# A change to a kernel

A Trainium2 kernel in raw Bass. Each change is traced through the code before it is run; then its result is given, and at the end why.

## The inputs

From the reference program:

~~~python
D_MODEL = 1024
BATCH = 1
SEQ = 256
DEPTH = 1
DEC_BATCH = 8
DEC_SEQ = 4
PAST_LEN = 2048
PAGE_SIZE = 128
SSM_WIDTH = D_MODEL // 2
SSM_GROUP = 16
SSM_GROUPS = SSM_WIDTH // SSM_GROUP
SSM_STATE = 64
DT_MIN = 0.001
DT_MAX = 0.1
ATT_WIDTH = D_MODEL // 2
ATT_HEADS = 4
V_DIM = ATT_WIDTH // ATT_HEADS
HEAD_DIM = V_DIM // 2
QK_DIM = 2 * HEAD_DIM
IN_COLS = SSM_WIDTH + 3 * ATT_WIDTH
ROPE_THETA = 10000.0
Q_BLOCK = 128
NEG_INF = -1e30
N_EXPERTS = 32
TOP_K = 4
D_EXPERT = D_MODEL
SWIGLU_LIMIT = 7.0
SWIGLU_ALPHA = 1.702
MOE_BLOCK = 128
NORM_EPS = 1e-6
kernel_name = 'hybrid_s5_diffattn_moe_step'
~~~

The reference program's inputs, by name, type and shape:

~~~text
x_prompt: float32 [1, 256, 1024]
x_sample: float32 [8, 4, 1024]
cache_k: float32 [1, 160, 128, 4, 128]
cache_v: float32 [1, 160, 128, 4, 128]
state_ssm_re: float32 [1, 8, 32, 64]
state_ssm_im: float32 [1, 8, 32, 64]
page_table: int32 [8, 16]
norm_mix_g: float32 [1, 1024]
w_in: float32 [1, 1024, 2048]
ssm_lambda_re: float32 [1, 32, 64]
ssm_lambda_im: float32 [1, 32, 64]
ssm_log_dt: float32 [1, 32]
ssm_b_re: float32 [1, 32, 64, 16]
ssm_b_im: float32 [1, 32, 64, 16]
ssm_c_re: float32 [1, 32, 16, 64]
ssm_c_im: float32 [1, 32, 16, 64]
ssm_d: float32 [1, 32, 16]
ssm_w_glu: float32 [1, 512, 512]
ssm_b_glu: float32 [1, 512]
lambda_q1: float32 [1, 64]
lambda_k1: float32 [1, 64]
lambda_q2: float32 [1, 64]
lambda_k2: float32 [1, 64]
attn_subln_g: float32 [1, 128]
w_branch_ssm: float32 [1, 512, 1024]
w_branch_attn: float32 [1, 512, 1024]
w_gate: float32 [1, 1024, 2048]
b_gate: float32 [1, 2048]
w_out: float32 [1, 1024, 1024]
norm_ffn_g: float32 [1, 1024]
w_router: float32 [1, 1024, 32]
b_router: float32 [1, 32]
w_gate_up: float32 [1, 32, 1024, 2048]
b_gate_up: float32 [1, 32, 2048]
w_down: float32 [1, 32, 1024, 1024]
b_down: float32 [1, 32, 1024]
norm_final_g: float32 [1024]
~~~

## The kernel

This version passes the check below. Parts that the changes do not touch are left out, as marked.

~~~python
import math
from contextlib import ExitStack
import numpy as np
import concourse.bass as bass
from concourse import mybir
ALU = mybir.AluOpType
ACT = mybir.ActivationFunctionType
AX = mybir.AxisListType
F32 = mybir.dt.float32
I32 = mybir.dt.int32
U32 = mybir.dt.uint32
ds = bass.ds
P = 128
D = 1024
KD = D // P
SEQ = 256
NB = 8
NS = 4
NSMP = NB * NS
T = SEQ + NSMP
TILES = [(0, 128), (128, 128), (256, 32)]
PAST = 2048
PAGE = 128
NPG = PAST // PAGE
H = 4
DV = 128
HD = 64
QC = 2 * NS
G, GH, SP_ = 32, 16, 64
NJ = G * SP_ // P
NCT = 4
W5 = SEQ + NB * (NS + 1)
NE = 32
TOPK = 4
CAP = 64
NOVER = 17
NJOB = NE + NOVER
LIMIT = 7.0
ALPHA = 1.702
EPS = 1e-6
LAM_INIT = 0.8 - 0.6 * math.exp(0.0)
RND = 12582912.0
SCALE = HD ** -0.5
NEG = -1e30
NSLOT = 12
CONST_COLS = {}
# ... lines 47 to 52 left out
NCONST = _at
def constants():
    c = np.zeros((P, NCONST), np.float32)
    def put(name, a):
        o, n = CONST_COLS[name]
        c[:a.shape[0], o:o + n] = a.reshape(a.shape[0], n)
# ... lines 59 to 62 left out
    pos = np.concatenate([np.arange(SEQ), np.tile(PAST + np.arange(NS), NB)]).astype(np.float32)
# ... lines 64 to 71 left out
    put("tau", np.broadcast_to(np.concatenate([np.arange(1, SEQ + 1), np.tile(np.arange(NS + 1), NB)]), (P, W5)))
# ... lines 73 to 91 left out
RING = [(f"w_in{k}", k, 1, 1) for k in range(8)]
# ... lines 93 to 102 left out
NRAW, NSPLIT = 6, 3
RAW0 = NSLOT - NRAW
POOL_CHUNKS = (3, 7, 11)
def chunk_raw(i):
    return RAW0 + i % NRAW
def chunk_loaded(q, i):
    return (q * 2 + (i // NRAW - (i % NRAW < 4))) * 16 + (_loads[chunk_raw(i)] + 16)
def chunk_used(q, i):
    return q * 12 + (i - 3)
def chunk_low(q, i):
    pool = i in POOL_CHUNKS
    mine = [k for k in range(12) if (k in POOL_CHUNKS) == pool]
    return pool, q * len(mine) + (mine.index(i) + 1 - sum(k < 4 for k in mine))
def loaded_at(name, i=0):
    return LOAD0[name] + 16 * NDMA[name] + i * (16 * NDMA[name])
def free_at(name, i=0):
    return USE0[name] + i
def numbered(stages):
    at, out = 0, {}
    for name, n in stages:
        out[name] = at
        at += n
    return out
ACT_JOB = numbered([("u", 4), ("z0", 8)] + [q for ct in range(4) for q in (
    [(f"gate{ct}", 4)] + [(f"z{ct + 1}", 8)] * (ct < 3))] + [("wT", 8), ("glu", 4), ("end", 0)])
DVE_JOB = numbered([("hT", 5), ("vec", 1), ("prm", 1), ("x0", 1), ("qkv", 9), ("B", 8), ("C", 2), ("y", 4), ("fin", 1),
                    ("qk", 6), ("s", 8), ("oS", 1), ("oT", 3), ("bs", 8), ("ba", 8), ("out", 6), ("h2T", 5), ("lg", 3),
                    ("pos", 3), ("cnt", 1), ("end", 0)])
def build(nc, A):
    with ExitStack() as ctx:
        def sb(name, shape, dt=F32):
            return ctx.enter_context(nc.sbuf_tensor(name, shape, dt))
        def sem(name):
            return ctx.enter_context(nc.semaphore(name))
        psum = ctx.enter_context(nc.psum_tensor("psum", [P, 8, 512], F32))
        def base():
            return (nc.sbuf_base + 31) // 32 * 32
# ... lines 140 to 142 left out
        arena = sb("arena", [P, 25568])
        def rounded(name, byte, shape):
            return nc.alloc_sbuf_tensor_at(name, shape, mybir.dt.float32r, offset=byte)
        cst = sb("cst", [P, NCONST])
        ydram = nc.dram_tensor("expert_rows", (NJOB * CAP, D), F32, kind="Internal").ap()
        def C(name, n=P):
            o, w = CONST_COLS[name]
            return cst[0:n, o:o + w]
        ident, ones = C("ident"), C("ones")
        def at(off, *dims, n=P):
            size = math.prod(dims)
            v = arena[0:n, off:off + size]
            if len(dims) == 1:
                return v
            names = [f"d{i}" for i in range(len(dims))]
            return v.rearrange(f"p ({' '.join(names)}) -> p {' '.join(names)}", **dict(zip(names, dims)))
# ... lines 159 to 201 left out
        E = at(I0 + 5632, NPG, H * QC)
# ... lines 203 to 220 left out
        R = I0 + 6144
# ... lines 222 to 302 left out
        e_sel, e_bg, e_bd, e_gath, e_xg, e_xh, e_xs = (sem("selection_ready"), sem("gate_bias_row_ready"), sem("down_bias_row_ready"),
                                                             sem("rows_selected"), sem("rows_copied"),
                                                             sem("x_high"), sem("x_split_ready"))
        e_guL, e_sum, e_g, e_u, e_sig, e_m, e_act, e_turn, e_ah, e_as = (
            sem("gate_up_low_copied"), sem("gate_up_summed"), sem("gate_clamped"), sem("up_clamped"), sem("sigmoid_done"),
            sem("gate_times_sigmoid"), sem("activation_ready"), sem("rows_turned"), sem("act_high"), sem("act_split_ready"))
        e_extra = sem("extra_job_done")
        e_yL, e_y, e_out = sem("down_low_copied"), sem("rows_summed"), sem("rows_written")
        c_hi, c_lov, c_lop, c_free = sem("chunk_high"), sem("chunk_low_by_vector"), sem("chunk_low_by_gpsimd"), sem("chunk_used")
        block = ctx.enter_context(nc.Block())
        def slot(name):
            return ring[:, SLOT[name], :]
        def wait_loaded(eng, name, i=0):
            eng.wait_ge(loaded[SLOT[name]], loaded_at(name, i))
# ... lines 317 to 322 left out
        def wait_low(eng, q, i):
            pool, n = chunk_low(q, i)
            eng.wait_ge(c_lop if pool else c_lov, n)
        def extra_jobs(eng):
            eng.wait_ge(s_route, 1)
            return eng.value_load(jobi[0:1, 2 * NOVER:2 * NOVER + 1], min_val=0, max_val=NOVER)
# ... lines 329 to 332 left out
            def load(name, src, dst=None):
                if free_at(name):
                    sp.wait_ge(freed[SLOT[name]], free_at(name))
                sp.dma_start(slot(name) if dst is None else dst, src).then_inc(loaded[SLOT[name]], 16)
# ... lines 337 to 342 left out
            def pages_of(kind, cache, b):
                for s in range(4):
                    name = f"{kind}{s}"
                    sp.wait_ge(freed[SLOT[name]], free_at(name, b))
                    for j in range(4):
                        page = sp.value_load(pages[0:1, ds(b * NPG + (4 * s + j), 1)], min_val=0, max_val=159)
                        sp.dma_start(ring[:, SLOT[name], j * 512:(j + 1) * 512],
                                     cache[ds(page, 1), :, :].rearrange("o p n -> p (o n)")).then_inc(loaded[SLOT[name]], 16)
# ... lines 351 to 368 left out
            def chunk(q, i, e):
                s = chunk_raw(i)
                qq, ii = (q, i - NRAW) if i >= NRAW else (q - 1, i + NRAW)
                wait_low(sp, qq, ii)
                if i < 8:
                    sp.dma_start(ring[:, s, :], wgu[ds(e, 1), i, :, :].rearrange("o p n -> p (o n)")).then_inc(loaded[s], 16)
                else:
                    sp.dma_start(ring[:, s, :].rearrange("p (k n) -> p k n", k=2),
                                 wdn[ds(e, 1), i - 8, :, :, :].rearrange("o p k n -> p (o k) n")).then_inc(loaded[s], 16)
            def first_chunk(c):
                s = chunk_raw(c + 4)
                if c < NRAW:
                    sp.wait_ge(freed[s], _uses[s])
                else:
                    wait_low(sp, 0, c + 4 - NRAW)
                sp.dma_start(ring[:, s, :], wgu[0, c, :, :]).then_inc(loaded[s], 16)
# ... lines 385 to 411 left out
        def _(act):
            n_step = [0]
            def step(ins):
                n_step[0] += 1
                ins.then_inc(as_, 1)
                act.wait_ge(as_, n_step[0])
# ... lines 418 to 431 left out
                (bin_[:, 1], A["ssm_b_im"][0].rearrange("(j a) p h -> (a p) j h", a=2)),
            ]
            for i, name in enumerate(["ssm_c_re", "ssm_c_im"]):
                src = A[name][0].rearrange("(c g) h p -> (g h) c p", c=NCT)
                for a in range(2):
                    small.append((cdup[:, i, :, a * 64:(a + 1) * 64], src))
            for i, name in enumerate(["lambda_q1", "lambda_k1", "lambda_q2", "lambda_k2"]):
                small.append((lamv[:, i, :], A[name][0].partition_broadcast(P)))
            for dst, src in small:
                act.dma_start(dst, src).then_inc(s_par, 16)
            n_small = len(small)
            assert n_small == 19
            act.wait_ge(s_x, 48)
            act.wait_ge(ps, 2)
            def rms(t, n, dump, done):
                step(nc.scalar.activation(dump[0:n, :], x[0:n, t, :], ACT.Square, accum_out=sc[0:n, t:t + 1]))
                nc.scalar.activation(sc[0:n, t:t + 1], sc[0:n, t:t + 1], ACT.Sqrt, scale=1.0 / D, bias=epsc[0:n, :]).then_inc(done, 1)
            for t, (t0, n) in enumerate(TILES):
                rms(t, n, normj, s_ssq)
            act.wait_ge(s_par, 16 * n_small)
            nc.scalar.activation(logdt[:, 2:4], logdt[:, 0:2], ACT.Exp).then_inc(s_dt, 1)
            act.wait_ge(s_lre, 1)
            nc.scalar.activation(prm[:, 0, :], pw[:, 1, :], ACT.Exp).then_inc(s_mag, 1)
            act.wait_ge(s_lamd, 1)
            nc.scalar.activation(sc[:, 8:10], sc[:, 6:8], ACT.Exp).then_inc(s_lame, 1)
            act.wait_ge(s_fr, 1)
            nc.scalar.activation(pw[:, 4, :], prm[:, 1, :], ACT.Sin, scale=2 * math.pi * (1 - 2e-7))
            step(nc.scalar.activation(pw[:, 5, :], prm[:, 1, :], ACT.Abs))
            nc.scalar.activation(pw[:, 6, :], pw[:, 5, :], ACT.Sin, bias=halfpi[0:16, :], scale=-2 * math.pi * (1 - 2e-7)
                                 ).then_inc(s_trig, 1)
            def job(i):
                act.wait_ge(act_full, i + 1)
                return psum[:, i % 4, :]
            def tables(ct):
                act.wait_ge(s_angT, ct + 1)
                nc.scalar.activation(sinT[:, :, :], cosT[:, :, :], ACT.Sin, scale=2 * math.pi * (1 - 2e-7))
                step(nc.scalar.activation(cosT[:, :, :], cosT[:, :, :], ACT.Abs))
                nc.scalar.activation(cosT[:, :, :], cosT[:, :, :], ACT.Sin, bias=halfpi[:, :],
                                     scale=-2 * math.pi * (1 - 2e-7)).then_inc(s_tabT, 1)
            for i in range(4):
                nc.scalar.activation(uT[:, i, :], job(ACT_JOB["u"] + i)[:, 0:T], ACT.Copy).then_inc(act_done, 1)
            act.wait_ge(s_prm, 1)
            def inputs(ct):
                if ct:
                    act.wait_ge(s_zfree, ct)
                for jj in range(4):
                    for c, z in enumerate((zr, zi)):
                        pz = job(ACT_JOB[f"z{ct}"] + 2 * jj + c)
                        nc.scalar.activation(z[:, jj, 0:SEQ], pz[:, 0:SEQ], ACT.Copy)
                        nc.scalar.activation(z[:, jj, SEQ:W5].rearrange("p (b s) -> p b s", s=NS + 1)[:, :, 1:],
                                             pz[:, SEQ:T].rearrange("p (b s) -> p b s", s=NS), ACT.Copy).then_inc(act_done, 1)
            tables(0)
            inputs(0)
            for ct in range(NCT):
                for i in range(4 * ct, 4 * ct + 4):
                    nc.scalar.activation(gates[:, i, :], job(ACT_JOB[f"gate{ct}"] + i % 4)[:, 0:T], ACT.Sigmoid,
                                         bias=vecT[:, 8 + i:9 + i]).then_inc(act_done, 1)
                if ct + 1 < NCT:
                    inputs(ct + 1)
                    tables(ct + 1)
            act.wait_ge(s_kvtok, 1)
            kvo = [(A["o_k_prompt"], A["o_k_sample"], qk[:, 1]), (A["o_v_prompt"], A["o_v_sample"], vt)]
            for o_p, o_s, src in kvo:
                op = o_p[0, 0].rearrange("s h d -> s (h d)")
                for t in range(2):
                    act.dma_start(op[t * 128:(t + 1) * 128, :], src[:, t, :]).then_inc(s_kvout, 16)
                act.dma_start(o_s[0].rearrange("b s h d -> (b s) (h d)"), src[0:NSMP, 2, :]).then_inc(s_kvout, 16)
            act.wait_ge(s_fin, 1)
            for c, (o_p, o_s) in enumerate([(A["o_re_prompt"], A["o_re_sample"]), (A["o_im_prompt"], A["o_im_sample"])]):
                act.dma_start(o_p[0, 0].rearrange("(j a) p -> j (a p)", a=2), frow[0:NJ, c, :]).then_inc(s_out, 16)
                act.dma_start(o_s[0].rearrange("b (j a) p -> (b j) (a p)", a=2), frow[:, 2 + c, :]).then_inc(s_out, 16)
            act.wait_ge(s_s5, 1)
            late = [(gvec, A["norm_ffn_g"][0].partition_broadcast(P)),
                    (wr, A["w_router"][0].rearrange("(k p) n -> p k n", p=P)),
                    (brt, A["b_router"][0].partition_broadcast(P)),
                    (subg, A["attn_subln_g"][0].partition_broadcast(P))]
            for dst, src in late:
                act.dma_start(dst, src).then_inc(s_late, 16)
            nc.scalar.activation(yT[:, :, :], yT[:, :, :], ACT.Gelu_apprx_tanh).then_inc(s_gelu, 1)
            def p_exp(n):
                act.wait_ge(s_nb, n + 1)
                w = 128 * (n // 4 + 1)
                for c in range(2):
                    ins = nc.scalar.activation(pE[:, n % 2, c, 0:w], pS[:, n % 2, c, 0:w], ACT.Exp, scale=SCALE,
                                               bias=st4[:, n % 2, c:c + 1], accum_out=st4[:, n % 2, 2 + c:3 + c])
                step(ins)
                nc.scalar.activation(sc[:, 14:15], C("ones")[:, 0:1], ACT.Copy).then_inc(s_pexp, 1)
            p_exp(0)
            for n in range(8):
                if n + 1 < 8:
                    p_exp(n + 1)
                w = 128 * (n // 4 + 1)
                nc.scalar.activation(pWT[:, n % 2, 0:w // 128, :],
                                     job(ACT_JOB["wT"] + n)[:, 0:w].rearrange("p (k q) -> p k q", q=P),
                                     ACT.Copy).then_inc(act_done, 1)
            def keys(i, lo, hi):
                for pg in range(lo, hi):
                    act.wait_ge(s_ktr, i * NPG + (pg + 1))
                    nc.scalar.activation(kt[:, pg % 4, :], psum[:, pg % 4, :], ACT.Copy).then_inc(s_ktev, 1)
            def exps(i):
                act.wait_ge(s_sh, i + 1)
                nc.scalar.activation(En[:, :], sn[:, :], ACT.Exp, scale=SCALE)
                nc.scalar.activation(E[:, :, :], s_sb[:, :, :], ACT.Exp, scale=SCALE).then_inc(s_ex, 1)
            def head_rms(t, n):
                act.wait_ge(s_hsum, t + 1)
                nc.scalar.activation(st4[0:n, 2, :], st4[0:n, 0, :], ACT.Sqrt, scale=1.0 / DV, bias=epsc[0:n, :]).then_inc(s_hrms, 1)
            for t in range(2):
                head_rms(t, 128)
            keys(0, 0, NPG)
            with act.Fori(1, NB) as i:
                keys(i, 0, 9)
                exps(i - 1)
                keys(i, 9, NPG)
            exps(NB - 1)
            head_rms(2, NSMP)
            act.wait_ge(s_kvout, 96)
            act.wait_ge(dve_done, DVE_JOB["s"])
            for t, (t0, n) in enumerate(TILES):
                act.dma_start(x[0:n, t, :], xin[t]).then_inc(s_xagain, 16)
            for i in range(4):
                nc.scalar.activation(sg[:, i, :], job(ACT_JOB["glu"] + i)[:, 0:T], ACT.Sigmoid,
                                     bias=vecT[:, 24 + i:25 + i]).then_inc(act_done, 1)
            for t, (t0, n) in enumerate(TILES):
                act.wait_ge(s_xres, t + 1)
                rms(t, n, junk, s_ssq2)
            for t, (t0, n) in enumerate(TILES):
                act.wait_ge(s_h2, t + 1)
                nc.scalar.activation(h2s[0:n, 0, t, :], h2[0:n, t, :], ACT.Copy).then_inc(s_h2h, 1)
            act.wait_ge(s_h2, 3)
            act.dma_start(gvec, A["norm_final_g"].partition_broadcast(P)).then_inc(s_gfin, 16)
            act.wait_ge(dve_done, DVE_JOB["lg"])
            act.wait_ge(s_h2s, 3)
            for half in range(2):
                act.dma_start(braw[32 * half:32 * half + 32, 0:2 * D], A["b_gate_up"][0]).then_inc(s_bias, 16)
                act.dma_start(braw[32 * half:32 * half + 32, 2 * D:3 * D], A["b_down"][0]).then_inc(s_bias, 16)
            for t, (t0, n) in enumerate(TILES):
                act.wait_ge(s_nmx, t + 1)
                step(nc.scalar.activation(gk[0:n, t, :], mx8[0:n, t, 0:TOPK], ACT.Exp, bias=nmx[0:n, t, :],
                                          accum_out=gsum[0:n, t, :]))
                nc.scalar.activation(sc[:, 14:15], C("ones")[:, 0:1], ACT.Copy).then_inc(s_gexp, 1)
            def high(q, i):
                act.wait_ge(loaded[chunk_raw(i)], chunk_loaded(q, i))
                if not (isinstance(q, int) and q * 12 + i < 4 + NSPLIT):
                    act.wait_ge(c_free, q * 12 + (i - 3 - NSPLIT))
                nc.scalar.activation(whi[:, i % NSPLIT, :], ring[:, chunk_raw(i), :], ACT.Copy).then_inc(c_hi, 1)
            def copy_gu(q, i):
                act.wait_ge(c_free, chunk_used(q, i))
                nc.scalar.activation(guL.rearrange("p (b n) -> p b n", b=4), psum[CAP:P, 0:4, :], ACT.Copy).then_inc(e_guL, 1)
            def sigm(j):
                act.wait_ge(e_g, j + 1)
                nc.scalar.activation(sig, gg, ACT.Sigmoid, scale=ALPHA).then_inc(e_sig, 1)
            def copy_x(j, shift=0):
                act.wait_ge(e_gath, j + (1 + shift))
                nc.scalar.activation(xa[0:CAP, :].rearrange("p (b n) -> p b n", b=2), psum[0:CAP, 6:8, :], ACT.Copy).then_inc(e_xg, 1)
            def high_x(turn):
                act.wait_ge(e_turn, turn)
                nc.scalar.activation(xs_[:, :, 0:CAP], turned_x, ACT.Copy).then_inc(e_xh, 1)
            def high_a(turn):
                act.wait_ge(e_turn, turn)
                nc.scalar.activation(as2[:, :, 0:CAP], turned_a, ACT.Copy).then_inc(e_ah, 1)
            def copy_y(q, i):
                act.wait_ge(c_free, chunk_used(q, i))
                nc.scalar.activation(yL.rearrange("p (b n) -> p b n", b=2), psum[CAP:P, 4:6, :], ACT.Copy).then_inc(e_yL, 1)
            act.wait_ge(s_mg, 1)
            act.wait_ge(dve_done, DVE_JOB["h2T"])
            for c in range(NSPLIT):
                high(0, 4 + c)
            copy_x(0)
            high_x(1)
            high(0, 4 + NSPLIT)
            copy_x(1)
            for c in range(NSPLIT + 1, 8):
                high(0, 4 + c)
            copy_gu(0, 11)
            high_x(2)
            high(1, 0)
            sigm(0)
            high(1, 1)
            with act.Fori(1, NE) as j:
                high(j, 2)
                high(j, 3)
                copy_x(j + 1)
                for i in (4, 5, 6):
                    high(j, i)
                high_a(j + 2)
                for i in (7, 8, 9):
                    high(j, i)
                copy_gu(j, 7)
                act.wait_ge(e_as, j)
                high_x(j + 2)
                high(j, 10)
                sigm(j)
                high(j, 11)
                high(j + 1, 0)
                high(j + 1, 1)
                copy_y(j, 11)
            high_a(NE + 2)
            for i in (2, 3):
                high(NE, i)
            copy_y(NE, 3)
            extra = extra_jobs(act)
            with act.Fori(0, NOVER) as o:
                with act.If(extra > o):
                    j = act.snap(o + NE)
                    copy_x(j, 1)
                    turn = act.snap(o * 2 + (NE + 3))
                    high_x(turn)
                    for c in range(12):
                        if c == 10:
                            copy_gu(o + NE, 11)
                            sigm(j)
                            high_a(turn + 1)
                        i = (c + 4) % 12
                        high(o + (NE + (c + 4) // 12), i)
                    copy_y(o + (NE + 1), 3)
                with act.Else():
                    act.wait_ge(s_route, 1)
            for t, (t0, n) in enumerate(TILES):
                act.wait_ge(s_comb, t + 1)
                rms(t, n, junk, s_ssq2)
            outs = [A["o_y_prompt"][0, 0:128, :], A["o_y_prompt"][0, 128:256, :], A["o_y_sample"].rearrange("b s d -> (b s) d")]
            for t, (t0, n) in enumerate(TILES):
                act.wait_ge(s_ynorm, t + 1)
                act.dma_start(outs[t], x[0:n, t, :]).then_inc(s_out, 16)
            act.wait_ge(s_kvout, 96)
            act.wait_ge(s_out, 16 * 7)
        @block.gpsimd
        def _(pool):
            pool.memset(halfpi[:, :], math.pi / 2).then_inc(ps, 1)
            pool.memset(epsc[:, :], EPS).then_inc(ps, 1)
            pool.memset(zeros, 0.0).then_inc(ps, 1)
            pool.wait_ge(ps, 3)
            pool.dma_start(ydram[NE * CAP:, :].rearrange("(p a) n -> p a n", p=64),
                           zeros.unsqueeze(1).to_broadcast([64, NOVER, D])).then_inc(s_zero, 16)
            pool.wait_ge(s_zero, 16)
            def low(q, i):
                pool.wait_ge(c_hi, q * 12 + (i - 3))
                nc.gpsimd.tensor_tensor(wlo[:, i % NSPLIT, :], ring[:, chunk_raw(i), :], whi[:, i % NSPLIT, :],
                                        ALU.subtract).then_inc(c_lop, 1)
            def rows_out(j):
                pool.wait_ge(e_y, j + 1)
                pool.dma_start(ydram[ds(j * CAP, CAP), :], yS).then_inc(e_out, 16)
            for i in POOL_CHUNKS:
                if i >= 4:
                    low(0, i)
            with pool.Fori(1, NE) as j:
                for i in POOL_CHUNKS:
                    low(j, i)
                rows_out(j - 1)
            for i in POOL_CHUNKS:
                if i < 4:
                    low(NE, i)
            rows_out(NE - 1)
            extra = extra_jobs(pool)
            with pool.Fori(0, NOVER) as o:
                with pool.If(extra > o):
                    for c in range(12):
                        if (c + 4) % 12 in POOL_CHUNKS:
                            low(o + (NE + (c + 4) // 12), (c + 4) % 12)
                    rows_out(o + NE)
                    pool.wait_ge(e_out, o * 16 + 16 * (NE + 1))
                    pool.sem_inc(e_extra, 1)
                with pool.Else():
                    pool.sem_inc(e_extra, 1)
            pool.wait_ge(e_out, 16 * NE)
            pool.wait_ge(e_extra, NOVER)
            for t, (t0, n) in enumerate(TILES):
                for k in range(TOPK):
                    pool.indirect_dma_start(ycomb[0:n, t, k, :], None, ydram,
                                            bass.IndirectOffsetOnAxis(rowi[0:n, t, k:k + 1], 0),
                                            bounds_check=NJOB * CAP - 1).then_inc(s_gath[t], 16)
        @block.tensor
        def _(pe):
            na, nd = [0], [0]
            def abank():
                i = na[0]
                na[0] += 1
                if i >= 4:
                    pe.wait_ge(act_done, i - 3)
                return psum[:, i % 4, :]
            def dbank():
                i = nd[0]
                nd[0] += 1
                if i >= 3:
                    pe.wait_ge(dve_done, i - 2)
                return psum[:, 4 + i % 3, :]
            def mm(out, a, b, start, stop):
                return nc.tensor.matmul(out, lhsT=a, rhs=b, start=start, stop=stop, skip_group_check=True)
            def tr(out, in_, n=P):
                return nc.tensor.transpose(out, in_, ident[0:n, 0:n])
            pe.wait_ge(s_const, 16)
            for t, (t0, n) in enumerate(TILES):
                pe.wait_ge(s_xn, t + 1)
                for half in range(2 if n == 128 else 1):
                    b = dbank()
                    ks = range(4 * half, 4 * half + 4) if n == 128 else range(8)
                    for i, k in enumerate(ks):
                        last = tr(b[:, i * n:(i + 1) * n], x[0:n, t, k * P:(k + 1) * P], n)
                    last.then_inc(dve_full, 1)
            pe.wait_ge(s_par, 16 * 19)
            tr(dbank()[:, 0:32], rows[0:32, :], 32).then_inc(dve_full, 1)
            pe.wait_ge(s_prm, 1)
            b = dbank()
            for i in range(4):
                last = tr(b[:, i * 16:(i + 1) * 16], prm[:, i, :], 16)
            last.then_inc(dve_full, 1)
            b = dbank()
            for i in range(2):
                last = tr(b[:, i * P:(i + 1) * P], x0rows[:, i, :])
            last.then_inc(dve_full, 1)
            pe.wait_ge(dve_done, DVE_JOB["prm"])
            for k in range(8):
                wait_loaded(pe, f"w_in{k}")
            for i in range(4):
                b = abank()
                for k in range(KD):
                    last = mm(b[:, 0:T], slot(f"w_in{k}")[:, i * P:(i + 1) * P], hT[:, k, :], k == 0, k == KD - 1)
                last.then_inc(act_full, 1)
            for t, (t0, n) in enumerate(TILES):
                for c in range(3):
                    b = dbank()
                    for k in range(KD):
                        last = mm(b[0:n, :], hT[:, k, t0:t0 + n], slot(f"w_in{k}")[:, 512 * (c + 1):512 * (c + 2)],
                                  k == 0, k == KD - 1)
                        if t == 2 and c == 2 and k < KD - 1:
                            last.then_inc(freed[SLOT[f"w_in{k}"]], 1)
                    last.then_inc(dve_full, 1)
            pe.wait_ge(dve_full, nd[0])
            pe.sem_inc(freed[SLOT["w_in7"]], 1)
            for c in range(2):
                for q in range(4):
                    b = dbank()
                    pe.wait_ge(s_Bpad, 1)
                    for i in range(4):
                        last = tr(b[:, i * P:(i + 1) * P], (padr, padi)[c][:, 4 * q + i, :])
                    last.then_inc(dve_full, 1)
            for c in range(2):
                b = dbank()
                for i in range(4):
                    last = tr(b[:, i * P:(i + 1) * P], cdup[:, c, i, :])
                last.then_inc(dve_full, 1)
            pe.wait_ge(act_done, ACT_JOB["z0"])
            pe.wait_ge(dve_done, DVE_JOB["C"])
            def s5_in(ct):
                for j in range(4 * ct, 4 * ct + 4):
                    for c in range(2):
                        mm(abank()[:, 0:T], bbT[:, c, j, :], uT[:, ct, :], True, True).then_inc(act_full, 1)
            def s5_out(ct):
                b = dbank()
                pe.wait_ge(s_xT5, ct + 1)
                for jj in range(4):
                    j = 4 * ct + jj
                    mm(b[:, 0:W5], padr[:, j, :], t1[:, jj, :], jj == 0, False)
                    last = mm(b[:, 0:W5], padi[:, j, :], t3[:, jj, :], False, jj == 3)
                last.then_inc(dve_full, 1)
            s5_in(0)
            for k in range(8):
                wait_loaded(pe, f"w_gate{k}")
            for i in range(16):
                b = abank()
                for k in range(KD):
                    last = mm(b[:, 0:T], slot(f"w_gate{k}")[:, i * P:(i + 1) * P], hT[:, k, :], k == 0, k == KD - 1)
                    if i == 15 and k < KD - 1:
                        last.then_inc(freed[SLOT[f"w_gate{k}"]], 1)
                last.then_inc(act_full, 1)
                if i % 4 == 3:
                    ct = i // 4
                    if ct + 1 < NCT:
                        s5_in(ct + 1)
                    if ct + 1 == NCT:
                        n_gate = na[0]
                    s5_out(ct)
            pe.wait_ge(act_full, n_gate)
            pe.sem_inc(freed[SLOT["w_gate7"]], 1)
            pe.wait_ge(dve_done, DVE_JOB["fin"])
            b = dbank()
            for c in range(2):
                tr(b[0:NJ, c * P:(c + 1) * P], finp[:, c, :])
            for c in range(2):
                last = tr(b[:, (2 + c) * P:(3 + c) * P], fins[:, c].rearrange("p b j -> p (b j)"))
            last.then_inc(dve_full, 1)
# ... lines 813 to 818 left out
            def p_scores(n):
                i, h = divmod(n, 4)
                b = dbank()
                w = 128 * (i + 1)
                for c in range(2):
                    last = mm(b[:, c * w:(c + 1) * w], qz[:, h, c, i * P:(i + 1) * P], kT[:, h, 0:w], True, True)
                last.then_inc(dve_full, 1)
# ... lines 826 to 843 left out
            def keys_turn(i, pg):
                if pg % 4 == 0:
                    pe.wait_ge(loaded[SLOT[f"K{pg // 4}"]], loaded_at(f"K{pg // 4}", i))
                for h in range(H):
                    last = tr(psum[:, pg % 4, h * P:(h + 1) * P], ring[:, SLOT[f"K{pg // 4}"], (pg % 4) * 512 + h * P:(pg % 4) * 512 + (h + 1) * P])
                last.then_inc(s_ktr, 1)
            def scores(i, pg):
                if pg == 0:
                    pe.wait_ge(s_qb, i + 1)
                pe.wait_ge(s_ktev, i * NPG + (pg + 1))
                for h in range(H):
                    last = mm(psum[:, 4, pg * 32 + h * QC:pg * 32 + (h + 1) * QC], kt[:, pg % 4, h * P:(h + 1) * P], qb[:, h, :], True, True)
                if pg % 4 == 3:
                    last.then_inc(freed[SLOT[f"K{pg // 4}"]], 1)
            def new_scores():
                for h in range(H):
                    last = mm(psum[0:NSMP, 5, h * QC:(h + 1) * QC], kT[:, h, SEQ:T], qb[:, h, :], True, True)
                last.then_inc(s_sc, 1)
            def max_turn(j):
                pe.wait_ge(s_do, j)
                pe.wait_ge(s_mx, j + 1)
                tr(psum[0:32, 6, 0:128], mx[:, :])
                tr(psum[0:32, 6, 128:160], sn[:, :], 32).then_inc(s_mxT, 1)
            def max_bcast(j):
                pe.wait_ge(s_diag, j + 1)
                mm(psum[:, 6, 160:192], ones[0:32, :], diag[:, :], True, True).then_inc(s_mb, 1)
            def denominators(j):
                pe.wait_ge(s_Es, j + 1)
                mm(psum[:, 6, 192:224], ones[:, :], Es[:, :], True, False)
                mm(psum[:, 6, 192:224], ones[0:32, :], En[:, :], False, True).then_inc(s_den, 1)
            def values(j):
                for pg in range(NPG):
                    if pg % 4 == 0:
                        pe.wait_ge(loaded[SLOT[f"V{pg // 4}"]], loaded_at(f"V{pg // 4}", j))
                    for h in range(H):
                        last = mm(psum[:, 7, h * QC:(h + 1) * QC], ring[:, SLOT[f"V{pg // 4}"], (pg % 4) * 512 + h * P:(pg % 4) * 512 + (h + 1) * P],
                                  E[:, pg, h * QC:(h + 1) * QC], pg == 0 and h == 0, False)
                    if pg % 4 == 3:
                        last.then_inc(freed[SLOT[f"V{pg // 4}"]], 1)
                for h in range(H):
                    last = mm(psum[:, 7, h * QC:(h + 1) * QC], vt[0:NSMP, 2, h * P:(h + 1) * P], En[:, h * QC:(h + 1) * QC], False, True)
                last.then_inc(s_dpv, 1)
# ... lines 886 to 987 left out
            def select(j, shift=0):
                pe.wait_ge(e_sel, j + (1 + 2 * shift))
                for t, (t0, n) in enumerate(TILES):
                    for p in range(2):
                        for half in range(2):
                            last = mm(psum[0:CAP, 6 + half, :], sel[0:n, t, :], h2s[0:n, p, t, half * 512:(half + 1) * 512],
                                      t == 0 and p == 0, t == 2 and p == 1)
                last.then_inc(e_gath, 1)
            def turn(j, shift=0):
                pe.wait_ge(e_xg, j + (1 + shift))
                for k in range(KD):
                    last = tr(turned[:, k, :], xa[:, k * P:(k + 1) * P])
                last.then_inc(e_turn, 1)
            def products(q, i, out, stat, steps, end=False):
                wait_low(pe, q, i)
                for r in range(steps):
                    for p, w in enumerate((whi, wlo)):
                        for b in range(4 // steps):
                            last = mm(psum[:, out + b, :], stat[:, r, :],
                                      w[:, i % NSPLIT, (r * (4 // steps) + b) * 512:(r * (4 // steps) + b + 1) * 512],
                                      False, end and r == steps - 1 and p == 1)
                last.then_inc(c_free, 1)
# ... lines 1010 to 1024 left out
            def down(j, chunks):
                pe.wait_ge(e_as, j + 1)
                pe.wait_ge(e_bd, j + 1)
                pe.wait_ge(e_y, j)
                for b in range(2):
                    mm(psum[:, 4 + b, :], bsd[:, :], bias_s[:, (4 + b) * 512:(5 + b) * 512], True, False)
                for k, (q, i) in enumerate(chunks):
                    products(q, i, 4, as2[:, 2 * k:2 * k + 2, :], 2, k == 3)
# ... lines 1033 to 1058 left out
        def _(v):
            n_step, n_bank = [0], [0]
            def step(ins):
                n_step[0] += 1
                ins.then_inc(vs, 1)
                v.wait_ge(vs, n_step[0])
            def job(stage, i):
                assert DVE_JOB[stage] + i == n_bank[0], (stage, i, n_bank[0])
                v.wait_ge(dve_full, n_bank[0] + 1)
                b = psum[:, 4 + n_bank[0] % 3, :]
                n_bank[0] += 1
                return b
            TT, TS, STT, CP = nc.vector.tensor_tensor, nc.vector.tensor_scalar, nc.vector.scalar_tensor_tensor, nc.vector.tensor_copy
            def bc(ap, axis, shape):
                return ap.unsqueeze(axis).to_broadcast(shape)
            def inverse(out, in_):
                step(nc.vector.reciprocal(out, in_))
# ... lines 1076 to 1179 left out
            for ct in range(NCT):
                J = slice(4 * ct, 4 * ct + 4)
# ... lines 1182 to 1201 left out
                def flat(a):
                    return a.rearrange("p j w -> p (j w)")
# ... lines 1204 to 1240 left out
            def p_first(n):
                w = 128 * (n // 4 + 1)
                b = job("s", n)[:, 0:2 * w].rearrange("p (c k) -> p c k", c=2)
                m = C("causal")[:, 256 - w:256].unsqueeze(1).to_broadcast([P, 2, w])
                step(TT(pS[:, n % 2, :, 0:w], b, m, ALU.add))
                v.sem_inc(dve_done, 1)
                step(nc.vector.tensor_reduce(st4[:, n % 2, 0:2], pS[:, n % 2, :, 0:w], AX.X, ALU.max))
                step(TS(st4[:, n % 2, 0:2], st4[:, n % 2, 0:2], -SCALE, None, ALU.mult))
                v.sem_inc(s_nb, 1)
            def p_second(n):
                w = 128 * (n // 4 + 1)
                v.wait_ge(s_pexp, n + 1)
                if n >= 2:
                    v.wait_ge(act_full, ACT_JOB["wT"] + n - 1)
                r = st4[:, 2 + n % 2, 0:2]
                step(nc.vector.reciprocal(r, st4[:, n % 2, 2:4]))
                step(TT(r[:, 1:2], r[:, 1:2], sc[:, 11:12], ALU.mult))
                step(TS(pW[:, n % 2, 0:w], pE[:, n % 2, 0, 0:w], r[:, 0:1], None, ALU.mult))
                STT(pW[:, n % 2, 0:w], pE[:, n % 2, 1, 0:w], r[:, 1:2], pW[:, n % 2, 0:w], ALU.mult, ALU.add).then_inc(s_w, 1)
# ... lines 1260 to 1270 left out
            def head_norm(t, n):
                o = ot[0:n, t, :].rearrange("p (h d) -> p h d", h=H)
                sq = tmp2[0:n, :].rearrange("p (h d) -> p h d", h=H)
                step(TT(sq, o, o, ALU.mult))
                nc.vector.tensor_reduce(st4[0:n, 0, :], sq, AX.X, ALU.add).then_inc(s_hsum, 1)
                v.wait_ge(s_hrms, t + 1)
                inverse(st4[0:n, 1, :], st4[0:n, 2, :])
                step(TT(o, o, bc(st4[0:n, 1, :], 2, [n, H, DV]), ALU.mult))
                TT(o, o, subg[0:n, :].unsqueeze(1).to_broadcast([n, H, DV]), ALU.mult).then_inc(s_ln, 1)
            v.wait_ge(s_pvr, 2)
            STEPS = 6
            def cstep(ins, base, k):
                ins.then_inc(s_chain, 1)
                v.wait_ge(s_chain, base + (k + 1))
            def q_block(i):
                if not isinstance(i, int):
                    v.wait_ge(s_sc, i)
                CP(qb[:, :, :].rearrange("p h (c s) -> p h c s", c=2), qz[:, :, :, ds(i * NS + SEQ, NS)]).then_inc(s_qb, 1)
            def copy_max(i, base, k):
                v.wait_ge(s_sc, i + 1)
                cstep(CP(s_sb.rearrange("p g c -> p (g c)"), psum[:, 4, :]), base, k)
                cstep(TT(sn[:, :], psum[0:NSMP, 5, 0:32], C("newmask", NSMP)[:, ds(i * 32, 32)], ALU.add), base, k + 1)
                nc.vector.tensor_reduce(mx[:, :], s_sb.rearrange("p g c -> p c g"), AX.X, ALU.max).then_inc(s_mx, 1)
            def softmax(j, base, k):
                v.wait_ge(s_mxT, j + 1)
                cstep(nc.vector.tensor_reduce(mcol, psum[0:32, 6, 0:160], AX.X, ALU.max), base, k)
                TS(diag, ident[0:32, 0:32], mcol[:, 0:1], None, ALU.mult).then_inc(s_diag, 1)
                v.wait_ge(s_mb, j + 1)
                TT(s_sb, s_sb, psum[:, 6, 160:192].unsqueeze(1).to_broadcast([P, NPG, 32]), ALU.subtract)
                cstep(TT(sn[:, :], sn[:, :], psum[0:32, 6, 160:192], ALU.subtract), base, k + 1)
                v.sem_inc(s_sh, 1)
                v.wait_ge(s_ex, j + 1)
                nc.vector.tensor_reduce(Es, E.rearrange("p g c -> p c g"), AX.X, ALU.add).then_inc(s_Es, 1)
            def finish(j, base, k):
                v.wait_ge(s_den, j + 1)
                cstep(nc.vector.reciprocal(rden, psum[:, 6, 192:224]), base, k)
                v.wait_ge(s_dpv, j + 1)
                cstep(TT(on.rearrange("p h c s -> p (h c s)"), psum[:, 7, 0:32], rden, ALU.mult), base, k + 1)
                STT(oTs[:, :, ds(j * NS, NS)], on[:, :, 1, :], sc[:, 11:12], on[:, :, 0, :], ALU.mult, ALU.add).then_inc(s_do, 1)
            for t in range(2):
                head_norm(t, 128)
            q_block(0)
            copy_max(0, 0, 0)
            with v.Fori(1, NB) as i:
                base = (i - 1) * STEPS + 2
                q_block(i)
                softmax(i - 1, base, 0)
                copy_max(i, base, 2)
                finish(i - 1, base, 4)
            softmax(NB - 1, 2 + (NB - 1) * STEPS, 0)
            finish(NB - 1, 2 + (NB - 1) * STEPS, 2)
            step(CP(ot[0:NSMP, 2, :], job("oS", 0)[0:NSMP, :]))
            v.sem_inc(dve_done, 1)
            head_norm(2, NSMP)
            for t, (t0, n) in enumerate(TILES):
                CP(oT[:, :, t0:t0 + n], job("oT", t)[:, 0:H * n].rearrange("p (h q) -> p h q", h=H)).then_inc(dve_done, 1)
            v.wait_ge(act_done, ACT_JOB["glu"] + 4)
            TT(yT, yT, sg, ALU.mult).then_inc(s_yglu, 1)
            for i in range(KD):
                TT(mg[:, i, :], gates[:, i, :], job("bs", i)[:, 0:T], ALU.mult).then_inc(dve_done, 1)
            for i in range(KD):
                step(TT(tmp, gates[:, KD + i, :], job("ba", i)[:, 0:T], ALU.mult))
                v.sem_inc(dve_done, 1)
                step(TT(mg[:, i, :], mg[:, i, :], tmp, ALU.add))
            v.sem_inc(s_mg, 1)
            v.wait_ge(s_xagain, 48)
            for t, (t0, n) in enumerate(TILES):
                for half in range(2):
                    xx = x[0:n, t, half * 512:(half + 1) * 512]
                    step(TT(xx, xx, job("out", 2 * t + half)[0:n, :], ALU.add))
                    v.sem_inc(dve_done, 1)
                v.sem_inc(s_xres, 1)
            for t, (t0, n) in enumerate(TILES):
                v.wait_ge(s_ssq2, t + 1)
                inverse(sc[0:n, 3:4], sc[0:n, t:t + 1])
                step(STT(h2[0:n, t, :], x[0:n, t, :], sc[0:n, 3:4], gvec[0:n, :], ALU.mult, ALU.mult))
                v.sem_inc(s_h2, 1)
            for t, (t0, n) in enumerate(TILES):
                v.wait_ge(s_h2h, t + 1)
                TT(h2s[0:n, 1, t, :], h2[0:n, t, :], h2s[0:n, 0, t, :], ALU.subtract).then_inc(s_h2s, 1)
            at_h = 0
            for t, (t0, n) in enumerate(TILES):
                for half in range(2 if n == 128 else 1):
                    kk = 4 if n == 128 else 8
                    CP(h2T[:, 4 * half:4 * half + kk, t0:t0 + n],
                       job("h2T", at_h)[:, 0:kk * n].rearrange("p (k q) -> p k q", k=kk)).then_inc(dve_done, 1)
                    at_h += 1
            for t, (t0, n) in enumerate(TILES):
                step(TT(lg[0:n, t, :], job("lg", t)[0:n, 0:NE], brt[0:n, :], ALU.add))
                v.sem_inc(dve_done, 1)
                step(nc.vector.max(mx8[0:n, t, :], lg[0:n, t, :]))
                step(nc.vector.max_index(eight[0:n, t, :], mx8[0:n, t, :], lg[0:n, t, :]))
                TS(nmx[0:n, t, :], mx8[0:n, t, 0:1], -1.0, None, ALU.mult).then_inc(s_nmx, 1)
                step(CP(idxf[0:n, t, :], eight[0:n, t, 0:TOPK]))
                step(TT(oneh[0:n, t], C("iota", n)[:, 0:NE].unsqueeze(1).to_broadcast([n, TOPK, NE]),
                        bc(idxf[0:n, t, :], 2, [n, TOPK, NE]), ALU.is_equal))
                step(nc.vector.tensor_reduce(mask[0:n, t, :], oneh[0:n, t].rearrange("p k e -> p e k"), AX.X, ALU.add))
                v.sem_inc(s_mask, 1)
            for t, (t0, n) in enumerate(TILES):
                v.wait_ge(s_gexp, t + 1)
                step(nc.vector.reciprocal(gsum[0:n, t, :], gsum[0:n, t, :]))
                TS(gk[0:n, t, :], gk[0:n, t, :], gsum[0:n, t, :], None, ALU.mult)
            for t, (t0, n) in enumerate(TILES):
                b = job("pos", t)[0:n, 0:NE]
                step(STT(posm[0:n, t, 0:NE], b, 1.0, mask[0:n, t, :], ALU.add, ALU.mult))
                TS(posm[0:n, t, 0:NE], posm[0:n, t, 0:NE], -1.0, None, ALU.add)
                nc.vector.memset(posm[0:n, t, NE:NE + 2], -1.0)
                step(TT(tk[0:n, t], oneh[0:n, t], b.unsqueeze(1).to_broadcast([n, TOPK, NE]), ALU.mult))
                v.sem_inc(dve_done, 1)
                step(nc.vector.tensor_reduce(slotk[0:n, t, :], tk[0:n, t], AX.X, ALU.add))
            step(CP(cnt[:, 0, :], job("cnt", 0)[:, 0:NE]))
            v.sem_inc(dve_done, 1)
            step(TS(cnt[:, 1, :], cnt[:, 0, :], float(CAP), None, ALU.is_gt))
            for m in range(2, 5):
                step(STT(cnt[:, 1, :], cnt[:, 0, :], float(m * CAP), cnt[:, 1, :], ALU.is_gt, ALU.add))
            step(nc.vector.tensor_tensor_scan(cnt[:, 2, :], C("ones")[:, 0:NE], cnt[:, 1, :], 0.0, ALU.mult, ALU.add))
            step(TT(cnt[:, 3, :], cnt[:, 2, :], cnt[:, 1, :], ALU.subtract))
            jobs, full = C("jobs"), [P, NOVER, NE]
            step(TT(ytab, bc(jobs, 2, full), cnt[:, 2, :].unsqueeze(1).to_broadcast(full), ALU.is_ge))
            step(nc.vector.tensor_reduce(jobf[:, 0:NOVER], ytab, AX.X, ALU.add))
            step(TT(ytab, ytab, cnt[:, 1, :].unsqueeze(1).to_broadcast(full), ALU.mult))
            step(nc.vector.tensor_reduce(jobf[:, NOVER:2 * NOVER], ytab, AX.X, ALU.add))
            step(TT(jobf[:, NOVER:2 * NOVER], jobs, jobf[:, NOVER:2 * NOVER], ALU.subtract))
            step(TS(jobf[:, NOVER:2 * NOVER], jobf[:, NOVER:2 * NOVER], 1.0, 4.0, ALU.add, ALU.min))
            step(TS(jobf[:, 0:NOVER], jobf[:, 0:NOVER], NE - 1.0, None, ALU.min))
            step(CP(jobf[:, 2 * NOVER:2 * NOVER + 1], cnt[:, 2, NE - 1:NE]))
            step(CP(jobi[:, :], jobf[:, :]))
            for t, (t0, n) in enumerate(TILES):
                step(TT(tk[0:n, t], oneh[0:n, t], cnt[0:n, 3, :].unsqueeze(1).to_broadcast([n, TOPK, NE]), ALU.mult))
                step(nc.vector.tensor_reduce(basek[0:n, t, :], tk[0:n, t], AX.X, ALU.add))
                step(TS(big[0:n, t, :], slotk[0:n, t, :], float(CAP), None, ALU.is_ge))
                step(STT(basek[0:n, t, :], basek[0:n, t, :], float(NE - 1), idxf[0:n, t, :], ALU.add, ALU.subtract))
                step(TT(basek[0:n, t, :], basek[0:n, t, :], big[0:n, t, :], ALU.mult))
                step(TT(basek[0:n, t, :], basek[0:n, t, :], idxf[0:n, t, :], ALU.add))
                step(STT(rowf[0:n, t, :], basek[0:n, t, :], float(CAP), slotk[0:n, t, :], ALU.mult, ALU.add))
                step(CP(rowi[0:n, t, :], rowf[0:n, t, :]))
            v.wait_ge(s_bias, 64)
            step(CP(bias_s[:, :], braw))
            step(TT(bias_s[32:64, :], braw[32:64, :], bias_s[32:64, :], ALU.subtract))
            v.sem_inc(s_bsplit, 1)
            v.sem_inc(s_route, 1)
            def select(j, e, t=None, shift=0):
                if not (isinstance(j, int) and j == 0):
                    v.wait_ge(e_gath, j + shift)
                for s, (t0, n) in enumerate(TILES):
                    if t is None:
                        ins = TS(sel[0:n, s, :], C("iota", n), posm[0:n, s, ds(e, 1)], None, ALU.is_equal)
                    else:
                        ins = TS(sel[0:n, s, :], C("iota", n), C("tile0", n)[:, ds(t, 1)], posm[0:n, s, ds(e, 1)],
                                 ALU.add, ALU.is_equal)
                ins.then_inc(e_sel, 1)
            def bias_row(out, e, done):
                TS(out[:, :], C("upper", 64), C("expert", 64)[:, ds(e, 1)], None, ALU.mult).then_inc(done, 1)
            def low(q, i):
                if i in POOL_CHUNKS:
                    return
                v.wait_ge(c_hi, q * 12 + (i - 3))
                TT(wlo[:, i % NSPLIT, :], ring[:, chunk_raw(i), :], whi[:, i % NSPLIT, :], ALU.subtract).then_inc(c_lov, 1)
            def clamp(j):
                v.wait_ge(e_guL, j + 1)
                TT(gus.rearrange("p (b n) -> p b n", b=4), psum[0:CAP, 0:4, :], guL.rearrange("p (b n) -> p b n", b=4),
                   ALU.add).then_inc(e_sum, 1)
                v.wait_ge(e_sum, j + 1)
                TS(gg, gus[:, 0::2], LIMIT, None, ALU.min).then_inc(e_g, 1)
                TS(uu, gus[:, 1::2], LIMIT, -LIMIT, ALU.min, ALU.max).then_inc(e_u, 1)
            def activate(j):
                v.wait_ge(e_sig, j + 1)
                v.wait_ge(e_u, j + 1)
                TT(gg, gg, sig, ALU.mult).then_inc(e_m, 1)
                v.wait_ge(e_m, j + 1)
                STT(xa[CAP:P, :], uu, 1.0, gg, ALU.add, ALU.mult).then_inc(e_act, 1)
            def low_x(j, shift=0):
                v.wait_ge(e_xh, j + (1 + shift))
                TT(xs_[:, :, CAP:], turned_x, xs_[:, :, 0:CAP], ALU.subtract).then_inc(e_xs, 1)
            def low_a(j):
                v.wait_ge(e_ah, j + 1)
                TT(as2[:, :, CAP:], turned_a, as2[:, :, 0:CAP], ALU.subtract).then_inc(e_as, 1)
            def sum_y(j):
                v.wait_ge(e_yL, j + 1)
                v.wait_ge(e_out, j * 16)
                TT(yS.rearrange("p (b n) -> p b n", b=2), psum[0:CAP, 4:6, :], yL.rearrange("p (b n) -> p b n", b=2),
                   ALU.add).then_inc(e_y, 1)
            step(nc.vector.memset(xa[CAP:P, :], 0.0))
            select(0, 0)
            bias_row(bsg, 0, e_bg)
            bias_row(bsd, 0, e_bd)
            for c in range(NSPLIT):
                low(0, 4 + c)
            low_x(0)
            select(1, 1)
            for c in range(NSPLIT, 6):
                low(0, 4 + c)
            select(2, 2)
            for c in range(6, 8):
                low(0, 4 + c)
            clamp(0)
            bias_row(bsg, 1, e_bg)
            low_x(1)
            low(1, 0)
            activate(0)
            low(1, 1)
            with v.Fori(1, NE) as j:
                for i in (2, 3, 4, 5):
                    low(j, i)
                select(j + 2, j + 2)
                low(j, 6)
                low_a(j - 1)
                for i in (7, 8, 9):
                    low(j, i)
                clamp(j)
                bias_row(bsg, j + 1, e_bg)
                low_x(j + 1)
                low(j, 10)
                activate(j)
                low(j, 11)
                low(j + 1, 0)
                low(j + 1, 1)
                sum_y(j - 1)
                bias_row(bsd, j, e_bd)
            low_a(NE - 1)
            for i in (2, 3):
                low(NE, i)
            sum_y(NE - 1)
            most = extra_jobs(v)
            with v.Fori(0, NOVER) as o:
                with v.If(most > o):
                    j = v.snap(o + NE)
                    e = v.value_load(jobi[0:1, ds(o, 1)], min_val=0, max_val=NE - 1)
                    t = v.value_load(jobi[0:1, ds(o + NOVER, 1)], min_val=0, max_val=4)
                    select(j, e, t, 1)
                    bias_row(bsg, e, e_bg)
                    bias_row(bsd, e, e_bd)
                    low_x(j, 1)
                    for c in range(12):
                        if c == 10:
                            clamp(j)
                            activate(j)
                            low_a(j)
                        low(o + (NE + (c + 4) // 12), (c + 4) % 12)
                    sum_y(j)
                with v.Else():
                    v.wait_ge(s_route, 1)
            for t, (t0, n) in enumerate(TILES):
                v.wait_ge(s_gath[t], 16 * TOPK)
                for k in range(TOPK):
                    step(STT(x[0:n, t, :], ycomb[0:n, t, k, :], gk[0:n, t, k:k + 1], x[0:n, t, :], ALU.mult, ALU.add))
                v.sem_inc(s_comb, 1)
            v.wait_ge(s_gfin, 16)
            for t, (t0, n) in enumerate(TILES):
                v.wait_ge(s_ssq2, 3 + t + 1)
                inverse(sc[0:n, 3:4], sc[0:n, t:t + 1])
                step(STT(x[0:n, t, :], x[0:n, t, :], sc[0:n, 3:4], gvec[0:n, :], ALU.mult, ALU.mult))
                v.sem_inc(s_ynorm, 1)
_UNUSED = ()
_OUTS = [
    ("o_y_prompt", (1, SEQ, D)), ("o_y_sample", (NB, NS, D)),
    ("o_k_prompt", (1, 1, SEQ, H, DV)), ("o_v_prompt", (1, 1, SEQ, H, DV)),
    ("o_re_prompt", (1, 1, G, SP_)), ("o_im_prompt", (1, 1, G, SP_)),
    ("o_k_sample", (1, NB, NS, H, DV)), ("o_v_sample", (1, NB, NS, H, DV)),
    ("o_re_sample", (1, NB, G, SP_)), ("o_im_sample", (1, NB, G, SP_)),
]
def kernel(**inputs):
    import concourse.bacc as bacc
    from concourse.bass_utils import run_bass_kernel_spmd as run
    nc = bacc.Bacc("TRN2", target_bir_lowering=False, num_devices=1)
    arrays, A = {}, {}
    for name, a in {**inputs, "consts": constants()}.items():
        arrays[f"in_{name}"] = a = np.ascontiguousarray(a)
        A[name] = nc.dram_tensor(f"in_{name}", a.shape, mybir.dt.from_np(a.dtype), kind="ExternalInput").ap()
    for name, shape in _OUTS:
        A[name] = nc.dram_tensor(name, shape, F32, kind="ExternalOutput").ap()
    build(nc, A)
    r = run(nc, [arrays], core_ids=[0])
    return tuple(r.results[0][name] for name, _ in _OUTS)
~~~

## The check

Each version is built for the chip and then run in the instruction-level simulator with its race detector on. The run must end, and the outputs must be finite and agree with the reference within bounds. A version can fail by a data race, a semaphore race, a deadlock, NaN or inf, wrong values, a read of memory that it has not written, or a refusal by the build. The simulator fills memory that was never written with NaN and refuses most reads of bytes that still belong to an earlier tile.

## Change 1, to the kernel above

~~~diff
--- before.py
+++ after.py
@@ -614,16 +614,16 @@
                 for i in (4, 5, 6):
                     high(j, i)
                 high_a(j + 2)
-                for i in (7, 8, 9):
+                for i in (7, 8, 9, 10):
                     high(j, i)
                 copy_gu(j, 7)
                 act.wait_ge(e_as, j)
                 high_x(j + 2)
-                high(j, 10)
+                high(j, 11)
                 sigm(j)
-                high(j, 11)
                 high(j + 1, 0)
                 high(j + 1, 1)
+                act.wait_ge(e_u, j + 1)
                 copy_y(j, 11)
             high_a(NE + 2)
             for i in (2, 3):
@@ -1475,14 +1475,13 @@
                 select(j + 2, j + 2)
                 low(j, 6)
                 low_a(j - 1)
-                for i in (7, 8, 9):
+                for i in (7, 8, 9, 10):
                     low(j, i)
                 clamp(j)
                 bias_row(bsg, j + 1, e_bg)
                 low_x(j + 1)
-                low(j, 10)
+                low(j, 11)
                 activate(j)
-                low(j, 11)
                 low(j + 1, 0)
                 low(j + 1, 1)
                 sum_y(j - 1)
~~~

### Trace

1. Hunks in order.
   - ACT loop: `high(j, 10)` goes before `copy_gu(j, 7)` (whi slot 1, ring slot 10, c_hi).
   - ACT loop: `high(j, 11)` goes before `sigm(j)` (whi slot 2, ring slot 11).
   - ACT loop: a new `act.wait_ge(e_u, j + 1)` stands before `copy_y(j, 11)` (yL, PSUM banks 4-5).
   - DVE loop: `low(j, 10)` goes before `clamp(j)` (wlo slot 1, c_lov).
   - DVE loop: `low(j, 11)` goes before `activate(j)`.

2. DVE `low(j, 11)`: `if i in POOL_CHUNKS: return`, with `POOL_CHUNKS = (3, 7, 11)`, so it emits nothing. GpSimd makes that low part. The move is empty.

3. Counts. ACT still splits 2..11, then 0 and 1 of j+1, in that order, so each low's `c_hi >= q*12+(i-3)` still names its own chunk. DVE order stays 2,4,5,6,8,9,10,0,1, so the c_lov numbers of `chunk_low` hold. Trip 1: chunk 10 is c_hi 19, and 11 is 20. Trip 31: 379 and 380.

4. Does early `high(j, 10)` overwrite a whi slot in use? It waits `c_free >= q*12+(i-6)`: j=1 gives 16, and `chunk_used(1, 7)` = 12+4 = 16. Slot 10%3 = 1 held chunk 7, whose products have then finished, along with the GpSimd low they waited for. `low(1, 10)` writes wlo slot 1 after c_hi 19, so it inherits that order. Both slots are free at that point.

5. Can step 4's waits close a cycle? `copy_gu(j, 7)` needs the same count 16, so only the ring load is extra. SP's `chunk(j, 10)` waits for the low of (j, 4), which DVE issues early in the trip. Chunk 7 needs GpSimd's low of 7, and that needs only `high(j, 7)`. `clamp(j)` then follows `low(j, 10)` and meets e_guL. No printed edge leads back from chunk 7 to clamp.

6. Does `high(j, 11)` ahead of `sigm(j)` block? It needs c_free = j*12+5, chunk (j, 8) used; at j=1 that is 17. The pairing of `copy_y(j, 11)` with `sum_y(j - 1)` places `down(j-1)` on chunks 8..11. It waits e_as j (`low_a(j - 1)`, earlier in this trip), e_bd j (the initial row plus trips 1..j-1), e_y j-1 (`sum_y(j-2)`, trip j-1), and the low of 8, issued before clamp. None needs sigm(j) or activate(j). The ring load needs `low(j, 5)`, also earlier. The PE caller's lines are left out; no printed line gives it another wait here.

7. The following splits: `high(j+1, 0)` needs chunk 9 used, and `high(j+1, 1)` needs chunk 10. Lows 9 and 10 now precede clamp, so these do not wait on activation. DVE `activate(j)` needs sigm(j), which is behind `high(j, 11)` only. `low(j+1, 0)` follows. At j=31 the same splits serve q=32, and the epilogue continues at (32, 2).

8. What order did the old `low(j, 10)` supply? It stood after clamp, bsg and `low_x(j+1)`, so c_free of chunk 10, hence `copy_y(j, 11)`, implied both clamp reads of gus had ended. Now `copy_y` could write yL while `TS(uu, gus[:, 1::2]...)` runs, if yL shares bytes with gus (the layout is left out). The new wait covers it: `clamp(0)` gives e_u=1, `clamp(1)` gives 2, and trip 1 waits for 2. Trip 31 waits for 32, which `clamp(31)` gives. The reads of gg and guL are covered as well: sigm waited e_g, and clamp itself waits e_sum before either TS. The Trainium skill calls the VectorE queue strict FIFO, but `copy_y` runs on ScalarE, so the explicit completion semaphore matters. Activate's own reads were never ordered before copy_y by low 10, since activate came after it.

9. Was PE's next gate/up protected through chunk 10 too? Bias matmuls into banks 0-3 need clamp's PSUM read finished. `gate_up` is left out; `bias_row(bsg, j + 1, e_bg)` is issued after clamp has waited e_sum, and low (j+1, 0) comes later still. Banks 6-7 and `low_x(j+1)` likewise precede `low(j+1, 0)`. No printed access loses its order.

10. PSUM engines: moved highs and lows touch only SBUF. `copy_gu` reads banks 0-3 before e_guL lets clamp in, while PE may write banks 4-5 for down. The `wait_ge(e_as, j)` before `high_x` is untouched, so the bank 6-7 readers still alternate.

11. Could the e_u wait itself hang? `clamp(j)` needs only e_guL and `low(j, 10)`, both fed earlier on ACT. It returns.

12. The riskiest new access is copy_y's write of yL beside clamp's second read of gus, closed by `act.wait_ge(e_u, j + 1)`. What remains is the hidden PE order around chunks 10-11. The forecast is that the version passes.

Verdict before the run: it passes the check (chance of passing: 87 in 100).

### Result

The version passed the check.

## Why change 1 passed

A near version failed with a data race:

~~~text
RaceCondition: Single-core race (core 0)
WRITE(arena) without proper synchronization with prior op READ(arena) which is DVE instruction #584, but this WRITE is only synchronized with DVE instructions through #583.
Prior Instruction I-5527 : DVE TensorScalarPtr out=[dt.float32@arena_set+24192:[[25568, 64], [1, 1024]]] in=[dt.float32@arena_set+10497:[[25568, 64], [2, 1024]], 7, -7] op0=AluOpType.min reverse0=False op1=AluOpType.max reverse1=False apply_transpose=False is_tensor_scalar_addr=False is_scalar_tensor_tensor=False is_tensor_tensor_scan=False negate_second_output=False  update:S[up_clamped]++1
[cut]
~~~

From that version to this one:

~~~diff
--- before.py
+++ after.py
@@ -624,4 +624,5 @@
                 high(j + 1, 0)
                 high(j + 1, 1)
+                act.wait_ge(e_u, j + 1)
                 copy_y(j, 11)
             high_a(NE + 2)
~~~

The weakest place is `copy_y(j, 11)`, which writes `yL` on ScalarE. Before the change, `low(j, 10)` followed `clamp(j)` on VectorE. The chunk-10 count that ACT awaited before `copy_y` therefore also implied that clamp's reads of `gus` had ended. With `low(j, 10)` moved ahead of `clamp(j)`, that implication is gone. `sigm(j)` waits `e_g`, which covers only the first `TS`, the one writing `gg`.

The added `act.wait_ge(e_u, j + 1)` covers the second, `TS(uu, gus[:, 1::2], ...)`. In trip 1 it waits for 2, and `clamp(1)` supplies the second increment.

The near version lacked that one line. Its message names the `up_clamped` instruction as the prior read: bounds 7 and -7, step 2 from arena 10497. The write is synchronized only through DVE #583, likely the `TS` that raises `e_g`. The message does not print the writer. It is likely `copy_y`, the act that follows the added wait; the layout of `yL` is left out.

The rule comes from the message: a write on one engine needs synchronization with another engine's prior read of the same bytes. The new waits close no cycle in the printed lines: `clamp(j)` needs `copy_gu(j, 7)` and does not need `sigm(j)`. The simulator pass leaves the chip open (not run).

The trace in hindsight. Step 8 decided it: it found the order that `low(j, 10)` had supplied and the `e_u` wait that replaces it. Three steps understate a dependence, harmlessly:
- Step 5, "needs only `high(j, 7)`": in GpSimd's program order that low also follows `low(j, 3)` and, from trip 2 on, `rows_out(j - 2)`.
- Step 7, "behind `high(j, 11)` only": `sigm(j)` also follows `copy_gu`, the `e_as` wait and `high_x(j + 2)`, and waits `e_g`.
- Step 11, "needs only e_guL and `low(j, 10)`": clamp also waits `e_sum`, which its own first `TT` raises.

Steps 6 and 9 rested on the left-out PE caller and `gate_up`; step 8 rested on the unseen `yL` layout. The pass settles the first two for the simulator, and the near run makes the overlap likely. Step 8's "The reads of gg" is too broad: the `e_g` wait covers the `TS` that writes `gg`, not the later reads of `gg` in `activate(j)`.

To carry over. To carry over, when an instruction is moved ahead of another on one engine, check which later waits used its completion to imply the other's reads were over, and confirm that something which proves those reads complete, such as a semaphore on the last of them (here `e_u`, beyond `e_g`) or on a later compute instruction or drain of that engine, now orders the overwriting engine.
